# A change to a kernel

A Trainium2 kernel in raw Bass for eight cores. Each change is traced through the code before it is run; then its result is given, and at the end why.

## The inputs

From the reference program:

~~~python
D_MODEL = 1024
BATCH = 8
SEQ = 2048
DEPTH = 1
DEC_BATCH = 128
DEC_SEQ = 4
PAST_LEN = 16384
PAGE_SIZE = 128
N_META = 16
MIX_W = D_MODEL
POOL_W = MIX_W // 2
CONV_W = MIX_W - POOL_W
POOL_WINDOWS = (2, 4, 8, 16)
N_POOL_GROUPS = len(POOL_WINDOWS)
POOL_GC = POOL_W // N_POOL_GROUPS
POOL_BUF = max(POOL_WINDOWS) - 1
CONV_K = 3
D_FF = 2816
EPS = 1e-6
kernel_name = "hybrid_pool_shortconv_convffn_step"
def setup_inputs(seed: int = 0) -> dict:
    key = jax.random.key(seed)
    ks = jax.random.split(key, 20)
    n = jax.random.normal
    f32 = jnp.float32
    return {
        "x_prompt": n(ks[0], (BATCH, SEQ, D_MODEL), f32),
        "x_sample": n(ks[1], (DEC_BATCH, DEC_SEQ, D_MODEL), f32),
        "state_pool": n(ks[2], (DEPTH, DEC_BATCH, POOL_BUF, POOL_W), f32),
        "state_conv": n(ks[3], (DEPTH, DEC_BATCH, CONV_K - 1, CONV_W), f32),
        "state_ffn": n(ks[4], (DEPTH, DEC_BATCH, CONV_K - 1, 2 * D_FF), f32),
        "meta_tokens": n(ks[5], (N_META, D_MODEL), f32),
        "norm_mix": 1.0 + 0.05 * n(ks[6], (DEPTH, D_MODEL), f32),
        "w_in": n(ks[7], (DEPTH, D_MODEL, POOL_W + 3 * CONV_W), f32) * D_MODEL ** -0.5,
        "w_pool": n(ks[8], (DEPTH, N_POOL_GROUPS, POOL_GC, POOL_GC), f32) * POOL_GC ** -0.5,
        "pool_scale": 1.0 + 0.1 * n(ks[9], (DEPTH, POOL_W), f32),
        "conv_w": n(ks[10], (DEPTH, CONV_K, CONV_W), f32) * CONV_K ** -0.5,
        "w_out": n(ks[11], (DEPTH, MIX_W, D_MODEL), f32) * MIX_W ** -0.5,
        "norm_ffn": 1.0 + 0.05 * n(ks[12], (DEPTH, D_MODEL), f32),
        "w_up": n(ks[13], (DEPTH, D_MODEL, 2 * D_FF), f32) * D_MODEL ** -0.5,
        "ffn_conv_w": n(ks[14], (DEPTH, CONV_K, 2 * D_FF), f32) * CONV_K ** -0.5,
        "ffn_conv_b": 0.02 * n(ks[15], (DEPTH, 2 * D_FF), f32),
        "w_down": n(ks[16], (DEPTH, D_FF, D_MODEL), f32) * D_FF ** -0.5,
        "norm_final": 1.0 + 0.05 * n(ks[17], (D_MODEL,), f32),
    }
~~~

## The kernel

This version passes the check below. Parts that the changes do not touch are left out, as marked.

~~~python
from contextlib import ExitStack
import numpy as np
import concourse.bass as bass
import concourse.mybir as mybir
from concourse.bass_utils import run_bass_kernel_spmd
F32 = mybir.dt.float32
BF16 = mybir.dt.bfloat16
AF = mybir.ActivationFunctionType
ALU = mybir.AluOpType
D = 1024
NCORES = 8
SEQ = 2048
NMETA = 16
NSEQ = 16
DSEQ = 4
NPAD = 4
SOFF = NMETA + NPAD
NSM = SOFF + NSEQ * DSEQ
NQ = NSM // 4
DFF = 2816
NFF = 22
EPS = 1e-6
NST = 4
TW = 512
WINDOWS = (2, 4, 8, 16)
NSLOT = 8 + NFF
# ... lines 27 to 29 left out
NW = 4
NX = 5
C_G1, C_G2, C_PS, C_CW, C_FW, C_FB, NCST = 0, 8, 16, 20, 32, 164, 208
# ... lines 33 to 36 left out
    def __init__(self, eng, fn, deps, dsem, idx):
        self.eng = eng
        self.fn = fn
        self.deps = deps
        self.dsem = dsem
        self.idx = idx
        self.pos = None
        self.sig = None
        self.signal = False
class Prog:
    def __init__(self):
        self.ops = []
        self.last_writer = {}
        self.readers = {}
    def op(self, eng, fn, reads=(), writes=(), dsem=None):
# ... lines 52 to 69 left out
    def emit(self, nc, final_wait_ops=()):
# ... lines 71 to 98 left out
        with ExitStack() as es:
# ... lines 100 to 103 left out
            def run_stream(ename, eng):
                waited = {}
                for o in streams[ename]:
                    need = {}
                    for d in o.deps:
# ... lines 109 to 111 left out
                        if p.dsem is None and p.eng == o.eng and (o.eng == "pe" or o.pos - p.pos > SAME_ENG_DIST):
# ... lines 113 to 121 left out
                    if o.sig is not None:
                        ins.then_inc(sems[o.sig[0]], 16 if o.dsem is not None else 1)
# ... lines 124 to 144 left out
def build_nc():
    nc = bass.Bass("TRN2", target_bir_lowering=False)
    def din(name, shape):
        return nc.dram_tensor(name, shape, F32, kind="ExternalInput").ap()
    def dout(name, shape):
        return nc.dram_tensor(name, shape, F32, kind="ExternalOutput").ap()
    xp = din("xp", [SEQ, D])
# ... lines 152 to 155 left out
    w_pool = din("w_pool", [128, 512])
    cst = din("cst", [128, NCST])
# ... lines 158 to 169 left out
    P = Prog()
    finals = []
    with ExitStack() as es:
# ... lines 173 to 176 left out
        wslot = [sb(f"wslot{i}", [128, 8, 256], BF16)[:] for i in range(NW)]
        w_out_sb = sb("w_out_sb", [128, 8, D], BF16)
        w_down_sb = sb("w_down_sb", [128, NFF, D], BF16)
# ... lines 180 to 187 left out
        xrot = [sb(f"xrot{i}", [128, D]) for i in range(2)]
        hbuf = [sb(f"hbuf{i}", [128, D], BF16) for i in range(3)]
        hT = sb("hT", [128, 8, TW], BF16)
        aT = sb("aT", [128, 8, TW], BF16)
        actT = sb("actT", [128, NFF, TW], BF16)
# ... lines 193 to 195 left out
        def sm(shape, keys, dt=F32):
# ... lines 197 to 223 left out
        Um = [sm([31], [("Um", i), "zeros"]) for i in range(2)]
        Um.append(gfin_sb[:, 974:1005])
        Am = [[sm([31], [("smscr", 0)]) for i in range(2)], [gfin_sb[:, 608 + i * 31:639 + i * 31] for i in range(2)]]
        GCs = sm([NSM], ["GCs"])
        Xcv = [sm([NQ, 6], [("XcvN", i), ("XcvH", i), "zeros"]) for i in range(2)]
        Tcs = [sm([NQ, 4], [("Tcs", i)]) for i in range(2)]
        hTs = sm([8, NSM], ["hTs"], BF16)
        aTs = sm([8, NSM], [("aTs", k) for k in range(8)], BF16)
# ... lines 232 to 238 left out
        rs_all = sb("rs_all", [128, 64])
        Usave = sb("Usave", [128, 4, 15])
# ... lines 241 to 252 left out
        U = [carve(527) for _ in range(2)]
        AB = [carve(527) for _ in range(2)]
        GC = [carve(512)]
        CV = [carve(514) for _ in range(2)]
        TT = [carve(512) for _ in range(2)]
        assert off <= ARENA
# ... lines 259 to 265 stand in the diff
        TRF = [TR[i][:].rearrange("p a b -> p (a b)").bitcast(F32) for i in range(2)]
        NG = len(G)
        gctr = [0]
        trctr = [0]
# ... lines 270 to 272 left out
        def galloc(nref=1):
            assert gfree, "out of PSUM banks (program-order allocation)"
            i = gfree.pop(0)
            gref[i] = nref
            return i
        def gdone(i):
            gref[i] -= 1
            assert gref[i] >= 0
            if gref[i] == 0:
                gfree.append(i)
        def gk(g):
            return ("G", g)
        def gt(g):
            return ("Gt", g)
        def sub(g, k):
            return G[g][:, k * NSM:(k + 1) * NSM]
        S1T = ["arS1_dve", "arS1_pe", "arS1_pool"]
        S3T = ["arS3_act", "arS3_pool"]
# ... lines 291 to 296 stand in the diff
        x1_first = [True]
        def xr_of(s, i):
            return (4 * s + i) % NX
        def load_x1(s, i):
            r = xr_of(s, i)
            r0 = (s * 4 + i) * 128
            extra = []
            if r == NX - 1 and x1_first[0]:
                x1_first[0] = False
                extra = alias_keys_x
            P.op("sp", lambda e: e.dma_start(out=x1[r], in_=xp[r0:r0 + 128, :]),
                 writes=[("x1", r)] + extra, dsem=f"D_x1_{r}")
        load_x1(0, 0)
        P.op("sp", lambda e: e.dma_start(out=cst_sb[:], in_=cst[:, :]), writes=["cst"], dsem="D_cst")
# ... lines 311 to 321 stand in the diff
        def load_gfin():
            P.op("sp", lambda e: e.dma_start(out=gfin_sb[:], in_=gfin[:, :]), writes=["gfin", ("smscr", 1), ("Um", 2), ("UsN", 2), ("UsH", 2)], dsem="D_gfin")
# ... lines 324 to 336 left out
        def mk_ident():
            t = gfin_sb[:, 0:128]
            P.op("pool", lambda e: e.memset(t, 0.0), writes=["gfin"])
# ... lines 340 to 346 stand in the diff
        for q in range(4):
            res_dma(w_out_sb[:, 2 * q:2 * q + 2, :].rearrange("p a b -> p (a b)"),
                    w_out[:, q * 2 * D:(q + 1) * 2 * D], [("wo", 2 * q), ("wo", 2 * q + 1)], f"D_wout{q}")
# ... lines 350 to 365 stand in the diff
            while plan:
                kind, i = plan[-1]
                if upto is not None and kind == "w" and i >= upto:
                    return
                if kind == "r":
                    plan.pop()
                    dst, src, key, name = resident[i]
                    P.op("pool", lambda e, dst=dst, src=src: e.dma_start(out=dst, in_=src), writes=key, dsem=name)
                    continue
                if not free_slots:
                    return
                plan.pop()
# ... lines 378 to 384 stand in the diff
                P.op("pool", lambda e, slot=slot, t=t: e.dma_start(
                    out=wslot[slot].rearrange("p a b -> p (a b)"), in_=w_str[t, :, :]),
                    reads=[("x1", W_AFTER_X[i])] if i in W_AFTER_X else [], writes=[("W", slot)] + extra, dsem=f"D_w{slot}")
        wuse = [0]
        def next_weights():
            wi = wuse[0]
# ... lines 391 to 396 stand in the diff
            n = nctr[0]
# ... lines 398 to 408 left out
            P.op("act", lambda e: e.activation(out=rs_all[0:nrows, n:n + 1], in_=ss_all[0:nrows, n:n + 1], func=AF.Sqrt,
                                               scale=1.0 / D, bias=epst[0:nrows, :]),
                 reads=[("ss", n), "epst"], writes=[("rs", n)])
            return n
        def norm_recip(n, nrows):
            P.op("dve", lambda e: e.reciprocal(out=rs_all[0:nrows, n:n + 1], in_=rs_all[0:nrows, n:n + 1]),
                 reads=[("rs", n)], writes=[("rs", n)])
        class Steps:
            def __init__(self, *fns):
                self.fns = list(fns)
            def step(self):
                self.fns.pop(0)()
# ... lines 421 to 430 stand in the diff
                         reads=list(srckeys) + [("rs", n)], writes=[hk])
# ... lines 432 to 453 left out
        def v3(ap, b=4):
            return ap.rearrange("p (a b) -> p a b", b=b)
# ... lines 456 to 462 left out
        def load_xrot(s, i):
# ... lines 464 to 477 stand in the diff
                    ins = e.matmul(out_ap, lhsT=wslot[slot][:, k, half * 128:(half + 1) * 128],
                                   rhs=rhsT[:, k, c0:c0 + ncols], start=(k == 0), stop=(k == nk - 1))
                return ins
            P.op("pe", f, reads=[("W", slot)] + rhs_keys, writes=[g] if isinstance(g, tuple) else [gk(g), gt(g)])
# ... lines 482 to 572 stand in the diff
                P.op("pool", lambda e: e.tensor_copy(out=us[:, :, 0:15], in_=stp_sb[:, j, :, :]),
# ... lines 574 to 578 left out
                si = 0
                while m < W:
                    lo = 15 - (W - 2 * m)
# ... lines 582 to 597 left out
                def comb_op():
                    P.op("dve", comb, reads=[("smscr", sc), ("Um", b), ("UsN", b), "invcnt"],
# ... lines 600 to 652 stand in the diff
                def hist(e):
# ... lines 654 to 664 left out
                P.op("dve", lambda e: e.scalar_tensor_tensor(out=t[:], in0=x[:, :, 2:6], scalar=cc(C_CW + 3 * j + 2),
# ... lines 666 to 692 stand in the diff
            for gi in range(0, nk, per):
                ks = korder[gi:gi + per]
                def f(e, ks=ks, gi=gi):
                    for n, k in enumerate(ks):
                        first = (gi + n == 0)
# ... lines 698 to 703 left out
        def resid(dst, nrows, dkey, ga, gb):
# ... lines 705 to 710 left out
            gdone(gb)
# ... lines 712 to 724 stand in the diff
                P.op("pe", lambda e, h=h: e.matmul(G[gab[h]][:, :], lhsT=w_pool_sb[:, g, :],
                                                   rhs=w_out_sb[:, g, h * 512:(h + 1) * 512], start=True, stop=True),
                     reads=[("wpool", g), ("wo", g)], writes=[gk(gab[h]), gt(gab[h])])
            P.op("act", lambda e: e.activation(out=w_out_sb[:, g, 0:512], in_=G[gab[0]][:, :], func=AF.Copy),
                 reads=[gk(gab[0])], writes=[("wo", g), gt(gab[0])])
            P.op("act", lambda e: e.activation(out=w_out_sb[:, g, 512:1024], in_=G[gab[1]][:, :], func=AF.Copy),
                 reads=[gk(gab[1])], writes=[("wo", g), gt(gab[1])])
            gdone(gab[0])
            gdone(gab[1])
        WDOWN_KEYS = [("wdown", q) for q in range(11)]
        def mm_part(lhsT_of_k, lkey_of_k, nrows, wsb, wkeys, ks, first, last, ga, gb):
            def f(e):
                for n, k in enumerate(ks):
                    st, sp = first and n == 0, last and n == len(ks) - 1
                    e.matmul(G[ga][0:nrows, :], lhsT=lhsT_of_k(k), rhs=wsb[:, k, 0:512], start=st, stop=sp)
# ... lines 740 to 747 stand in the diff
            r = xr_of(s, i)
            resid(x1[r], 128, ("x1", r), *gab)
            hb, hk = next_hb()
# ... lines 751 to 757 stand in the diff
            ks = S2_KORDER[:5]
            mm_part(lambda k: aTs[:, k, 0:NSM], lambda k: ("aTs", k), NSM, w_out_sb, WOUT_KEYS, ks, True, False, ga, gb)
            mid()
            ks = S2_KORDER[5:]
# ... lines 762 to 768 left out
        def stage3(s, hook=None):
            small = (s == 0)
# ... lines 771 to 839 left out
            for j in range(NFF):
# ... lines 841 to 855 left out
                if small and j == 1:
# ... lines 857 to 863 left out
                    gsm = small_mm(nslot)
# ... lines 865 to 867 left out
                gsm = None
                if j + 1 < NFF:
                    nslot = next_weights()
                    if small:
# ... lines 872 to 878 stand in the diff
            xi = j % 2
# ... lines 880 to 917 left out
        def final_norm_store(dst, nrows, dkey, junk, junkkey, out_ap, src_rows, dsem):
            n = norm_stats(dst[0:nrows, :], nrows, junk, junkkey, [dkey])
            def out():
# ... lines 921 to 925 left out
                finals.append(P.op("sp", lambda e: e.dma_start(out=out_ap, in_=dst[lo:hi, :]), reads=[dkey], dsem=dsem))
            return out
        def s4_mm(i, ks, first, last, gab):
            mm_part(lambda k: actT[:, k, i * 128:(i + 1) * 128], lambda k: ("actT", k, i), 128, w_down_sb, WDOWN_KEYS,
                    ks, first, last, *gab)
        def s4_post(s, i, gab):
            r = xr_of(s, i)
            resid(x1[r], 128, ("x1", r), *gab)
            r0 = (s * 4 + i) * 128
            hb, hk = next_hb(False)
            return final_norm_store(x1[r], 128, ("x1", r), hb[:, :], hk, yp[r0:r0 + 128, :], (0, 128), f"D_y_{r}")
        ALLK = list(range(NFF))
        def s4_block(s, i):
            gab = (galloc(), galloc())
            s4_mm(i, ALLK, True, True, gab)
            return lambda: s4_post(s, i, gab)
        def s4_last(s, i):
# ... lines 943 to 973 left out
            for h, eng in ((0, "sp"), (1, "act")):
# ... lines 975 to 979 left out
                finals.append(P.op(eng, lambda e, hs_=hs_: e.dma_start(out=yp[r0:r0 + 128, hs_], in_=x[:, hs_]),
                                   reads=[kk], dsem=f"D_yl{h}"))
        def s4_small():
            ga, gb = galloc(), galloc()
            mm_tok(lambda k: actTs[:, k, 0:NSM], lambda k: ("actTs", k), NSM, w_down_sb, WDOWN_KEYS, ALLK, 1, ga, gb)
            resid(xs_sb, NSM, "xs", ga, gb)
            return final_norm_store(xs_sb, NSM, "xs", hs[0:NSM, :], "hs", ys[:, :], (SOFF, NSM), "D_ys")
        def window(s):
# ... lines 988 to 1020 left out
            gab = (galloc(), galloc())
            s4_mm(3, ALLK[0:8], True, False, gab)
            n2[3].step()
            n2[2].step()
            s4_mm(3, ALLK[8:16], False, False, gab)
# ... lines 1026 to 1036 stand in the diff
            finals.append(P.op("sp", lambda e: e.dma_start(out=o_pool_p[:, :], in_=Usave[:].rearrange("p a b -> p (a b)")),
                               reads=[("Usave", j) for j in range(4)], dsem="D_o1"))
            finals.append(P.op("sp", lambda e: e.dma_start(out=o_conv_p[:, :], in_=CVsave[:].rearrange("p a b -> p (a b)")),
                               reads=[("CVsave", j) for j in range(4)], dsem="D_o2"))
            finals.append(P.op("sp", lambda e: e.dma_start(out=o_ffn_p[:, :], in_=OFp[:].rearrange("p a b -> p (a b)")),
                               reads=[("OFp", c) for c in range(44)], dsem="D_o3"))
# ... lines 1043 to 1052 left out
        def keep_busy(n):
            def f(e):
                for _ in range(n):
                    ins = e.matmul(G[5][:, 0:128], lhsT=ident[:], rhs=ident[:], start=True, stop=True)
                return ins
            P.op("pe", f, reads=["ident"], writes=[gk(5), gt(5)])
        keep_busy(48)
        nb = [norm1_block(0, 0), norm1_block(0, 1)]
        nb[0].step()
        nb[1].step()
        nb[0].step()
        keep_busy(8)
# ... lines 1065 to 1108 stand in the diff
            if j == 0:
                n2.append(s2_small_post(*gab_s))
# ... lines 1111 to 1128 stand in the diff
                for i in range(2):
                    s4_mm(i, ALLK[0:NFF - 3], True, False, gabs[i])
                for i in range(2):
                    for k in ALLK[NFF - 3:]:
                        s4_mm(i, [k], False, k == NFF - 1, gabs[i])
                    s4_post(s, i, gabs[i])()
# ... lines 1135 to 1143 stand in the diff
        P.emit(nc, final_wait_ops=finals)
    return nc
# ... lines 1146 to 1148 left out
def kernel(x_prompt, x_sample, state_pool, state_conv, state_ffn, meta_tokens,
# ... lines 1150 to 1155 left out
    cst = np.zeros((128, NCST), np.float32)
# ... lines 1157 to 1167 left out
    for i, pair in enumerate(S1_PAIRS_G):
        for h, (kind, j) in enumerate(pair):
# ... lines 1170 to 1212 left out
    return tuple(np.ascontiguousarray(o.astype(np.float32)) for o in outs)
~~~

## The check

Each version is built for the chip and then run in the instruction-level simulator with its race detector on. The run must end, and the outputs must be finite and agree with the reference within bounds. A version can fail by a data race, a semaphore race, a deadlock, NaN or inf, wrong values, a read of memory that it has not written, or a refusal by the build. The simulator fills memory that was never written with NaN and refuses most reads of bytes that still belong to an earlier tile. The race detector takes semaphore waits and drains, with what follows from them, as order. Queue order serves between TensorE's matmuls and transposes, except in the row-tile case below; on another engine it does not order a compute instruction's write after an earlier compute instruction's read, whatever the distance. It also counts as data races, when nothing orders them, two engines on one PSUM bank and 32-partition quadrant, reads included; two matmuls from different row tiles of one tiling mode into one bank and quadrant; and two Pool instructions in which different Q7 cores both read or both write the same 16 partitions, the cores being counted from each operand's start partition. A wait on an engine's compute instruction covers its earlier compute instructions. Most reads of SBUF or PSUM bytes last written under another tensor's name are refused, padding included.

## Change 1, to the kernel above

~~~diff
--- before.py
+++ after.py
@@ -259,7 +259,24 @@
         NT1P = 5
         T1p = [arena[:, i * 1028:(i + 1) * 1028].rearrange("p (h n) -> p h n", h=2) for i in range(NT1P)]
         assert NT1P * 1028 <= ARENA
-        wp_f32 = actT[:, 0:2, :].rearrange("p a b -> p (a b)").bitcast(F32)
+        wp_f32 = actT[:, 16:18, :].rearrange("p a b -> p (a b)").bitcast(F32)
+        def wd_f32(q0, q1):
+            return w_down_sb[:, 2 * q0:2 * q1, :].rearrange("p a b -> p (a b)").bitcast(F32)
+        xt1 = [wd_f32(5, 6), wd_f32(6, 7)]
+        scr = wd_f32(7, 11)
+        U2 = [scr[:, 0:527], scr[:, 527:1054]]
+        AB2 = [scr[:, 1054:1581], scr[:, 1581:2108]]
+        GC2 = [scr[:, 2108:2620]]
+        TT2 = [scr[:, 2620:3132], scr[:, 3132:3644]]
+        T1SET = dict(U=U2, AB=AB2, GC=GC2, TT=TT2, tag="2", wd=[("wdown", q) for q in range(7, 11)])
+        def hT_of(s):
+            if s < 2:
+                return actT[:, 8 * s:8 * s + 8, :], lambda i, s=s: [("actT", j, i) for j in range(8 * s, 8 * s + 8)]
+            return hT, lambda i: [("hT", i)]
+        def aT_of(s):
+            if s == 1:
+                return hT, lambda k, i: ("hT", i)
+            return aT, lambda k, i: ("aT", k, i)
         EsV = Esave[:].rearrange("p (h c) t -> p h c t", h=2)
         G = [psum(f"G{i}", [128, TW]) for i in range(6)]
         TR = [psum(f"TR{i}", [128, 8, 128], BF16) for i in range(2)]
@@ -291,6 +308,8 @@
         def cc(col):
             return cst_sb[:, col:col + 1]
         wslot += [sm_arena[:, r * D:(r + 1) * D].bitcast(BF16).rearrange("p (a b) -> p a b", b=256) for r in range(1, 8)]
+        wslot += [w_down_sb[:, 2 * q:2 * q + 2, :].rearrange("p a b -> p (a b)").rearrange("p (a b) -> p a b", b=256)
+                  for q in range(1, 5)]
         alias_keys = {NW + r - 1: sm_keys(r * D, (r + 1) * D) for r in range(1, 8)}
         alias_keys_x = sm_keys(0, D)
         x1 = [x1b[:, i, :] for i in range(4)] + [sm_arena[:, 0:D]]
@@ -311,11 +330,21 @@
         for i in range(1, 4):
             load_x1(0, i)
         P.op("sp", lambda e: e.dma_start(out=xs_sb[0:NSM, :], in_=xsm[:, :]), writes=["xs"], dsem="D_xs")
+        def t1_src(i):
+            if i < 2:
+                return xrot[i][:], [("xrot", i)]
+            return xt1[i - 2], [("wdown", 3 + i)]
+        def load_t1(i):
+            dst, keys = t1_src(i)
+            P.op("sp", lambda e: e.dma_start(out=dst, in_=xp[(4 + i) * 128:(5 + i) * 128, :]),
+                 reads=[("W", 1)], writes=keys, dsem=f"D_xt1_{i}")
         def load_states_s1():
+            for i in range(4):
+                load_t1(i)
             P.op("sp", lambda e: e.dma_start(out=stc_sb.rearrange("p a b c -> p (a b c)"), in_=st_conv[:, :]),
                  writes=[("stc", j) for j in range(4)], dsem="D_stc")
             P.op("sp", lambda e: e.dma_start(out=stp_sb.rearrange("p a b c -> p (a b c)"), in_=st_pool[:, :]),
-                 reads=[("W", 1)], writes=[("stp", j) for j in range(4)], dsem="D_stp")
+                 writes=[("stp", j) for j in range(4)], dsem="D_stp")
         def load_states_s3():
             P.op("sp", lambda e: e.dma_start(out=stf_sb.rearrange("p a b c -> p (a b c)"), in_=st_ffn[:, :]),
                  reads=[("aT", 5, 0)], writes=[("stf", c) for c in range(44)], dsem="D_stf")
@@ -340,7 +369,9 @@
             P.op("pool", lambda e: e.affine_select(out=t, in_=t, pattern=[[-1, 128]], compare_op=ALU.not_equal, fill=1.0,
                                                    base=0, channel_multiplier=1), reads=["gfin"], writes=["gfin"])
             P.op("pool", lambda e: e.tensor_copy(out=ident[:], in_=t), reads=["gfin"], writes=["ident"])
-        wplan = [t for _ in range(NST) for t in range(NSLOT)]
+        wplan = list(range(NSLOT)) + list(range(8, NSLOT))
+        for _ in range(NST - 2):
+            wplan += list(range(NSLOT))
         resident = []
         def res_dma(dst, src, key, name):
             resident.append((dst, src, key, name))
@@ -350,16 +381,17 @@
         for q in range(11):
             res_dma(w_down_sb[:, 2 * q:2 * q + 2, :].rearrange("p a b -> p (a b)"),
                     w_down[:, q * 2 * D:(q + 1) * 2 * D], [("wdown", q)], f"D_wdown{q}")
-        RES_AFTER = {3: (0, 1), 5: (2,), 7: (3,), 11: (4, 5, 6, 7, 8, 9, 10), 16: (11,), 20: (12,), 25: (13,),
-                     29: (14,)}
+        RES_AFTER = {3: (0, 1), 5: (2, 3), 7: (4,), 13: (9,), 15: (10,), 17: (11,), 20: (12,), 23: (13,), 26: (14,)}
+        TMP0 = NW + 7
+        TMP_RES = {TMP0 + i: 5 + i for i in range(4)}
         W_AFTER_X = {0: 0, 1: 2}
         plan = []
         for wi in range(len(wplan)):
             plan.append(("w", wi))
             plan += [("r", r) for r in RES_AFTER.get(wi, ())]
-        assert [i for k, i in plan if k == "r"] == list(range(len(resident)))
+        assert sorted([i for k, i in plan if k == "r"] + list(TMP_RES.values())) == list(range(len(resident)))
         plan.reverse()
-        free_slots = list(range(NW))
+        free_slots = list(range(NW)) + list(TMP_RES)
         slot_of = {}
         alias_done = set()
         def pump(upto=None):
@@ -378,7 +410,7 @@
                 slot = free_slots.pop(0)
                 slot_of[i] = slot
                 extra = []
-                if slot >= NW and slot not in alias_done:
+                if NW <= slot < TMP0 and slot not in alias_done:
                     alias_done.add(slot)
                     extra = alias_keys[slot]
                 t = wplan[i]
@@ -391,6 +423,10 @@
             wuse[0] += 1
             return slot_of[wi]
         def release(slot):
+            if slot in TMP_RES:
+                dst, src, key, name = resident[TMP_RES[slot]]
+                P.op("pool", lambda e: e.dma_start(out=dst, in_=src), writes=key + [("W", slot)], dsem=name)
+                return
             free_slots.append(slot)
             pump()
         def norm_stats(src, nrows, junk, junkkey, srckeys, power=False):
@@ -421,10 +457,16 @@
             def __call__(self):
                 while self.fns:
                     self.step()
-        def norm_transpose(src, nrows, srckeys, hb, hk, dstT, col0, gcol, dstkeys, power=False):
+        def norm_transpose(src, nrows, srckeys, hb, hk, dstT, col0, gcol, dstkeys, power=False, act_scale=False):
             hbv = hb[0:nrows, :]
             n = norm_stats(src, nrows, hbv, hk, srckeys, power)
             def scale():
+                if act_scale:
+                    if not power:
+                        norm_recip(n, nrows)
+                    P.op("act", lambda e: e.activation(out=hbv, in_=src, func=AF.Copy, scale=rs_all[0:nrows, n:n + 1]),
+                         reads=list(srckeys) + [("rs", n)], writes=[hk])
+                    return
                 if power:
                     P.op("dve", lambda e: e.tensor_scalar(out=hbv, in0=src, scalar1=rs_all[0:nrows, n:n + 1],
                                                           scalar2=None, op0=ALU.mult),
@@ -464,14 +506,17 @@
             b = 4 * s + i
             P.op("sp", lambda e: e.dma_start(out=xrot[b % 2][:], in_=xp[b * 128:b * 128 + 128, :]),
                  writes=[("xrot", b % 2)], dsem=f"D_xrot{b % 2}")
-        def norm1_block(s, i, power=False):
+        def norm1_block(s, i, power=False, act_scale=False):
             if s == 0:
-                src, sk = x1[i], ("x1", i)
+                src, sk = x1[i], [("x1", i)]
+            elif s == 1:
+                src, sk = t1_src(i)
             else:
                 b = 4 * s + i
-                src, sk = xrot[b % 2][:], ("xrot", b % 2)
+                src, sk = xrot[b % 2][:], [("xrot", b % 2)]
             hb, hk = next_hb()
-            return norm_transpose(src, 128, [sk], hb, hk, hT, i * 128, C_G1, [("hT", i)], power)
+            dst, keys = hT_of(s)
+            return norm_transpose(src, 128, sk, hb, hk, dst, i * 128, C_G1, keys(i), power, act_scale)
         def mm_feat(slot, half, rhsT, rhs_keys, ncols, out_ap, g, nk=8, c0=0):
             def f(e):
                 for k in range(nk):
@@ -482,91 +527,100 @@
         S1_PAIRS = S1_PAIRS_G
         POST_RANK = {("u", False): 0, ("u", True): 0, ("gb", True): 1, ("v", True): 2, ("gc", True): 3, ("gc", False): 1,
                      ("gb", False): 2}
-        U_AT = ({3: (1, 1, 4), 2: (2, 2, 5), 1: (4, 4, 8), 0: (7, 7, 8)}, {3: (0,), 2: (1,), 1: (4,), 0: (7,)})
-        def stage1(s, mid=None):
-            small = (s == 0)
-            hkeys = [("hT", i) for i in range(4)]
-            slots = {}
-            hold = []
-            head = {}
-            if small:
-                for pi in range(2):
-                    head[pi] = (next_weights(), [galloc(), galloc()])
-                slot, gg = head[0]
-                for c0 in (0, 256):
-                    for half in range(2):
-                        mm_feat(slot, half, hT, [("hT", c0 // 128), ("hT", c0 // 128 + 1)], 256,
-                                G[gg[half]][:, c0:c0 + 256], gg[half], c0=c0)
-                mid()
-                slot, gg = head[1]
+        U_AT = ({3: (2.5, 1, 4), 2: (3, 2, 5), 1: (4, 4, 8), 0: (7, 7, 8)}, {3: (1,), 2: (2,), 1: (4,), 0: (8,)},
+                {3: (0,), 2: (1,), 1: (4,), 0: (7,)})
+        T0SET = dict(U=U, AB=AB, GC=GC, TT=TT, tag="", wd=[])
+        class Stage1:
+            def __init__(self, s):
+                self.s = s
+                self.small = (s == 0)
+                self.bs = T1SET if s == 1 else T0SET
+                self.src, keys = hT_of(s)
+                self.keys = keys
+                self.hkeys = [k for i in range(4) for k in keys(i)]
+                self.slots = {}
+                self.hold = []
+                self.banks = {}
+                self.pi = 0
+            def cols(self, pi, slot, c0, c1):
+                if pi not in self.banks:
+                    self.banks[pi] = [galloc(), galloc()]
+                gg = self.banks[pi]
+                ks = [k for i in range(c0 // 128, c1 // 128) for k in self.keys(i)]
                 for half in range(2):
-                    mm_feat(slot, half, hT, hkeys, TW, G[gg[half]][:, :], gg[half])
-            for pi, pair in enumerate(S1_PAIRS):
-                if pi in head:
-                    slot, gg = head[pi]
-                    gsm = galloc(2)
-                else:
-                    slot = next_weights()
-                    gsm = galloc(2) if small else None
-                if pi not in head:
-                    gg = [galloc(), galloc()]
-                    for half in range(2):
-                        mm_feat(slot, half, hT, hkeys, TW, G[gg[half]][:, :], gg[half])
+                    mm_feat(slot, half, self.src, ks, c1 - c0, G[gg[half]][:, c0:c1], gg[half], c0=c0)
+            def smalls(self, slot):
+                i = trctr[0] % 2
+                trctr[0] += 1
+                for half in range(2):
+                    mm_feat(slot, half, hTs, ["hTs"], NSM, TRF[i][:, half * NSM:(half + 1) * NSM], ("TR", i))
+                return i
+            def pair(self, slot, free):
+                s, small, bs, pi = self.s, self.small, self.bs, self.pi
+                self.pi += 1
+                pair = S1_PAIRS[pi]
+                if pi not in self.banks:
+                    self.cols(pi, slot, 0, TW)
+                gg = self.banks[pi]
+                gsm = self.smalls(slot) if small else None
                 for half, (kind, j) in enumerate(pair):
-                    slots[(kind, j)] = (gg[half], gsm, half)
-                if small:
-                    for half in range(2):
-                        mm_feat(slot, half, hTs, ["hTs"], NSM, sub(gsm, half), gsm)
-                release(slot)
+                    self.slots[(kind, j)] = (gg[half], gsm, half)
+                if free:
+                    release(slot)
+                if bs["tag"]:
+                    self.flush(pi)
                 for half, (kind, j) in sorted(enumerate(pair), key=lambda t: POST_RANK[t[1][0], "v" in (pair[0][0], pair[1][0])]):
-                    g = slots[(kind, j)][0]
+                    g = self.slots[(kind, j)][0]
                     if kind == "u":
-                        main_u_out(j, g)
+                        main_u_out(j, g, bs)
                         rest = small_u(j, gsm, half) if small else None
-                        fin_u = main_u(s, j, g)
-                        at = U_AT[min(s, 1)][j]
-                        hold.append((at[0], fin_u))
+                        fin_u = main_u(s, j, g, bs)
+                        at = U_AT[min(s, 2)][j]
+                        self.hold.append((at[0], fin_u))
                         if small:
                             cell = []
-                            hold.append((at[1], lambda rest=rest, cell=cell: cell.append(rest())))
-                            hold.append((at[2], lambda cell=cell: cell[0]()))
+                            self.hold.append((at[1], lambda rest=rest, cell=cell: cell.append(rest())))
+                            self.hold.append((at[2], lambda cell=cell: cell[0]()))
                     elif kind == "gc":
-                        gc_out(g, gsm if small else None, half)
+                        gc_out(g, gsm if small else None, half, bs)
                     elif kind == "v":
                         rest = small_cv(j, gsm, half) if small else None
-                        main_cv(s, j, g)
+                        main_cv(s, j, g, bs)
                         if rest is not None:
                             rest()
                     elif kind == "gb":
                         bj = j % 2
-                        P.op("dve", lambda e, g=g, j=j, bj=bj: e.tensor_tensor(
-                            out=aT[:, 4 + j, :], in0=G[g][:, :], in1=TT[bj], op=ALU.mult),
-                            reads=[gk(g), ("TT", bj)], writes=[("aT", 4 + j, i) for i in range(4)] + [gt(g), "arS1_dve"])
+                        dst, dk = aT_of(s)
+                        P.op("dve", lambda e, g=g, j=j, bj=bj, dst=dst: e.tensor_tensor(
+                            out=dst[:, 4 + j, :], in0=G[g][:, :], in1=bs["TT"][bj], op=ALU.mult),
+                            reads=[gk(g), ("TT" + bs["tag"], bj)] + bs["wd"],
+                            writes=[dk(4 + j, i) for i in range(4)] + [gt(g), "arS1_dve"])
                         gdone(g)
                         if small:
                             P.op("dve", lambda e, gsm=gsm, half=half, j=j, bj=bj: e.tensor_tensor(
-                                out=v3(aTs[:, 4 + j, :]), in0=v3(sub(gsm, half)), in1=Tcs[bj][:], op=ALU.mult),
-                                reads=[gk(gsm), ("Tcs", bj)], writes=[("aTs", 4 + j), gt(gsm)])
-                            gdone(gsm)
-                if small and pi == 1:
-                    scale_wpool()
-                if small and pi in (4, 5):
-                    fold(2 * pi - 8)
-                    fold(2 * pi - 7)
-                for fn in [f for (at, f) in hold if at == pi]:
+                                out=v3(aTs[:, 4 + j, :]), in0=v3(subT(gsm, half)), in1=Tcs[bj][:], op=ALU.mult),
+                                reads=[("TR", gsm), ("Tcs", bj)], writes=[("aTs", 4 + j), ("TRt", gsm)])
+                if not bs["tag"]:
+                    self.flush(pi)
+            def flush(self, pi):
+                for fn in [f for (at, f) in self.hold if at == pi]:
                     fn()
-            return [f for (at, f) in hold if at >= len(S1_PAIRS)]
+        def stage1(s):
+            st = Stage1(s)
+            for _ in S1_PAIRS:
+                st.pair(next_weights(), True)
+        def subT(i, half):
+            return TRF[i][:, half * NSM:(half + 1) * NSM]
         def small_u(j, gsm, half):
             W = WINDOWS[j]
             b = (0, 2, 1, 0)[j]
             sc = j % 2
             um, us = Um[b], Us[b]
-            sp_ap = sub(gsm, half)
+            sp_ap = subT(gsm, half)
             P.op("act", lambda e: e.activation(out=um[:, 15:31], in_=sp_ap[:, 0:16], func=AF.Copy),
-                 reads=[gk(gsm), "zeros"], writes=[("Um", b), gt(gsm)])
+                 reads=[("TR", gsm), "zeros"], writes=[("Um", b), ("TRt", gsm)])
             P.op("act", lambda e: e.activation(out=us[:, :, 15:19], in_=v3(sp_ap[:, SOFF:NSM]), func=AF.Copy),
-                 reads=[gk(gsm)], writes=[("UsN", b), gt(gsm)])
-            gdone(gsm)
+                 reads=[("TR", gsm)], writes=[("UsN", b), ("TRt", gsm)])
             P.op("act", lambda e: e.activation(out=Usave[:, j, :], in_=um[:, 16:31], func=AF.Copy),
                  reads=[("Um", b)], writes=[("Usave", j)])
             def rest():
@@ -600,53 +654,62 @@
                          writes=[("smscr", sc), ("aTs", j)])
                 return comb_op
             return rest
-        def main_u_out(j, g):
+        def main_u_out(j, g, bs):
             b = j % 2
-            u = U[b]
+            u, tag = bs["U"][b], bs["tag"]
             P.op("act", lambda e: e.activation(out=u[:, 15:527], in_=G[g][:, :], func=AF.Copy),
-                 reads=[gk(g)] + S3T, writes=[("UN", b), gt(g)])
+                 reads=[gk(g)] + S3T + bs["wd"], writes=[("UN" + tag, b), gt(g)])
             gdone(g)
-        def main_u(s, j, g):
+        def main_u(s, j, g, bs):
             W = WINDOWS[j]
             b = j % 2
-            u = U[b]
+            u, tag, ab = bs["U"][b], bs["tag"], "AB" + bs["tag"]
+            dst_a, dk = aT_of(s)
             P.op("act", lambda e: e.activation(out=u[:, 0:15], in_=Usave[:, j, :], func=AF.Copy),
-                 reads=[("Usave", j)] + S3T, writes=[("UH", b)])
+                 reads=[("Usave", j)] + S3T, writes=[("UH" + tag, b)])
             P.op("act", lambda e: e.activation(out=Usave[:, j, :], in_=u[:, 512:527], func=AF.Copy),
-                 reads=[("UN", b)], writes=[("Usave", j), "arS1_pool"])
-            def sums():
+                 reads=[("UN" + tag, b)], writes=[("Usave", j), "arS1_pool"])
+            uk = [("UH" + tag, b), ("UN" + tag, b)]
+            cell = [u]
+            def adds():
                 cur = u
                 m = 1
                 si = 0
                 while m < W:
                     lo = 15 - (W - 2 * m)
-                    dst = AB[si % 2]
-                    P.op("dve", lambda e, cur=cur, dst=dst, m=m, lo=lo: e.tensor_tensor(
+                    dst = bs["AB"][si % 2]
+                    P.op("pool" if tag else "dve", lambda e, cur=cur, dst=dst, m=m, lo=lo: e.tensor_tensor(
                         out=dst[:, lo:527], in0=cur[:, lo:527], in1=cur[:, lo - m:527 - m], op=ALU.add),
-                        reads=[("UH", b), ("UN", b), "AB"] + S3T, writes=["AB", "arS1_dve"])
+                        reads=uk + [ab] + S3T + bs["wd"], writes=[ab] + ([] if tag else ["arS1_dve"]))
                     cur = dst
                     m *= 2
                     si += 1
-                P.op("dve", lambda e, cur=cur: e.scalar_tensor_tensor(
-                    out=aT[:, j, :], in0=cur[:, 15:527], scalar=1.0 / W, in1=u[:, 15:527], op0=ALU.mult, op1=ALU.subtract),
-                    reads=["AB", ("UN", b)] + S3T, writes=[("aT", j, i) for i in range(4)] + ["arS1_dve"])
+                cell[0] = cur
+            def sums():
+                if not tag:
+                    adds()
+                cur = cell[0]
+                P.op("dve", lambda e: e.scalar_tensor_tensor(
+                    out=dst_a[:, j, :], in0=cur[:, 15:527], scalar=1.0 / W, in1=u[:, 15:527], op0=ALU.mult,
+                    op1=ALU.subtract),
+                    reads=[ab, ("UN" + tag, b)] + S3T + bs["wd"], writes=[dk(j, i) for i in range(4)] + ["arS1_dve"])
+            if tag:
+                adds()
             return sums
-        def gc_out(g, gsm, half):
-            P.op("act", lambda e: e.activation(out=GC[0], in_=G[g][:, :], func=AF.Copy),
-                 reads=[gk(g)] + S3T, writes=["GC", gt(g)])
+        def gc_out(g, gsm, half, bs):
+            P.op("act", lambda e: e.activation(out=bs["GC"][0], in_=G[g][:, :], func=AF.Copy),
+                 reads=[gk(g)] + S3T + bs["wd"], writes=["GC" + bs["tag"], gt(g)])
             gdone(g)
             if gsm is not None:
-                P.op("act", lambda e: e.activation(out=GCs[:, :], in_=sub(gsm, half), func=AF.Copy),
-                     reads=[gk(gsm)], writes=["GCs", gt(gsm)])
-                gdone(gsm)
+                P.op("act", lambda e: e.activation(out=GCs[:, :], in_=subT(gsm, half), func=AF.Copy),
+                     reads=[("TR", gsm)], writes=["GCs", ("TRt", gsm)])
         def small_cv(j, g_v, h_v):
             b = j % 2
             x = Xcv[b]
             t = Tcs[b]
-            v_ap = sub(g_v, h_v)
+            v_ap = subT(g_v, h_v)
             P.op("dve", lambda e: e.tensor_tensor(out=x[:, :, 2:6], in0=v3(v_ap), in1=v3(GCs[:, :]), op=ALU.mult),
-                 reads=[gk(g_v), "GCs"], writes=[("XcvN", b), gt(g_v)])
-            gdone(g_v)
+                 reads=[("TR", g_v), "GCs"], writes=[("XcvN", b), ("TRt", g_v)])
             P.op("act", lambda e: e.activation(out=CVsave[:, j, :], in_=x[:, 3, 4:6], func=AF.Copy),
                  reads=[("XcvN", b)], writes=[("CVsave", j)])
             def rest():
@@ -666,27 +729,28 @@
                                                               in1=t[:], op0=ALU.mult, op1=ALU.add),
                      reads=[("XcvN", b), ("Tcs", b)], writes=[("Tcs", b)])
             return rest
-        def main_cv(s, j, g_v):
+        def main_cv(s, j, g_v, bs):
             b = j % 2
             cv = CV[b]
-            t = TT[b]
-            gcb = GC[0]
+            t = bs["TT"][b]
+            gcb = bs["GC"][0]
+            tk = ("TT" + bs["tag"], b)
             P.op("act", lambda e: e.activation(out=cv[:, 0:2], in_=CVsave[:, j, :], func=AF.Copy),
                  reads=[("CVsave", j)] + S3T, writes=[("CVH", b)])
             P.op("dve", lambda e: e.tensor_tensor(out=cv[:, 2:514], in0=G[g_v][:, :], in1=gcb, op=ALU.mult),
-                 reads=[gk(g_v), "GC"] + S3T, writes=[("CVN", b), gt(g_v), "arS1_dve"])
+                 reads=[gk(g_v), "GC" + bs["tag"]] + S3T + bs["wd"], writes=[("CVN", b), gt(g_v), "arS1_dve"])
             gdone(g_v)
             P.op("act", lambda e: e.activation(out=CVsave[:, j, :], in_=cv[:, 512:514], func=AF.Copy),
                  reads=[("CVN", b)], writes=[("CVsave", j), "arS1_pool"])
             P.op("dve", lambda e: e.tensor_scalar(out=t, in0=cv[:, 0:512], scalar1=cc(C_CW + 3 * j), scalar2=None,
                                                   op0=ALU.mult),
-                 reads=[("CVN", b), ("CVH", b), "cst"] + S3T, writes=[("TT", b)])
+                 reads=[("CVN", b), ("CVH", b), "cst"] + S3T + bs["wd"], writes=[tk])
             P.op("dve", lambda e: e.scalar_tensor_tensor(out=t, in0=cv[:, 1:513], scalar=cc(C_CW + 3 * j + 1), in1=t,
                                                           op0=ALU.mult, op1=ALU.add),
-                 reads=[("CVN", b), ("CVH", b), ("TT", b)], writes=[("TT", b)])
+                 reads=[("CVN", b), ("CVH", b), tk] + bs["wd"], writes=[tk])
             P.op("dve", lambda e: e.scalar_tensor_tensor(out=t, in0=cv[:, 2:514], scalar=cc(C_CW + 3 * j + 2), in1=t,
                                                           op0=ALU.mult, op1=ALU.add),
-                 reads=[("CVN", b), ("TT", b)], writes=[("TT", b), "arS1_dve"])
+                 reads=[("CVN", b), tk] + bs["wd"], writes=[tk, "arS1_dve"])
         def mm_tok(lhsT_of_k, lkey_of_k, nrows, wsb, wkeys, korder, ngrp, ga, gb):
             nk = len(korder)
             per = (nk + ngrp - 1) // ngrp
@@ -712,13 +776,13 @@
         S2_KORDER = [4, 5, 3, 2, 6, 1, 7, 0]
         WOUT_KEYS = [("wo", k) for k in range(8)]
         def load_wpool():
-            P.op("sp", lambda e: e.dma_start(out=wp_f32, in_=w_pool[:, :]), reads=[("W", 1)], writes=[("actT", 0, i) for i in range(4)]
-                 + [("actT", 1, i) for i in range(4)], dsem="D_wpool")
+            P.op("sp", lambda e: e.dma_start(out=wp_f32, in_=w_pool[:, :]), writes=[("actT", 16, i) for i in range(4)]
+                 + [("actT", 17, i) for i in range(4)], dsem="D_wpool")
         def scale_wpool():
             for g in range(4):
                 P.op("act", lambda e, g=g: e.activation(out=w_pool_sb[:, g, :], in_=wp_f32[:, g * 128:(g + 1) * 128],
                                                         func=AF.Copy, scale=cc(C_PS + g)),
-                     reads=[("actT", 0, 0), "cst"], writes=[("wpool", g)])
+                     reads=[("actT", 16, 0), ("actT", 17, 0), "cst"], writes=[("wpool", g)])
         def fold(g):
             gab = (galloc(), galloc())
             for h in range(2):
@@ -740,8 +804,9 @@
                     ins = e.matmul(G[gb][0:nrows, :], lhsT=lhsT_of_k(k), rhs=wsb[:, k, 512:1024], start=st, stop=sp)
                 return ins
             P.op("pe", f, reads=[lkey_of_k(k) for k in ks] + list(wkeys), writes=[gk(ga), gk(gb), gt(ga), gt(gb)])
-        def s2_mm(i, ks, first, last, gab):
-            mm_part(lambda k: aT[:, k, i * 128:(i + 1) * 128], lambda k: ("aT", k, i), 128, w_out_sb,
+        def s2_mm(s, i, ks, first, last, gab):
+            src, key = aT_of(s)
+            mm_part(lambda k: src[:, k, i * 128:(i + 1) * 128], lambda k: key(k, i), 128, w_out_sb,
                     [("wo", k) for k in ks],
                     ks, first, last, *gab)
         def s2_post(s, i, gab):
@@ -751,7 +816,7 @@
             return norm_transpose(x1[r], 128, [("x1", r)], hb, hk, aT, i * 128, C_G2, [("aT", k, i) for k in range(8)])
         def s2_block(s, i):
             gab = (galloc(), galloc())
-            s2_mm(i, S2_KORDER, True, True, gab)
+            s2_mm(s, i, S2_KORDER, True, True, gab)
             return s2_post(s, i, gab)
         def s2_small_mm(mid):
             ga, gb = galloc(), galloc()
@@ -872,7 +937,7 @@
                         gsm = small_mm(nslot)
                 release(slot)
                 post(j, gs, gsm)()
-                if small:
+                if hook is not None:
                     hook(j)
             prev_tail()
         def small_bufs(j):
@@ -1026,11 +1091,49 @@
             n2[3].step()
             s4_mm(3, ALLK[16:NFF], False, True, gab)
             return lambda: s4_post(s, 3, gab)()
-        def sample_state_outputs():
+        def window0():
+            s = 0
+            g2 = (galloc(), galloc())
+            s2_mm(1, 0, S2_KORDER, True, True, g2)
+            n2 = [s2_post(1, 0, g2)]
+            gabs = [(galloc(), galloc()) for _ in range(2)]
+            for i in range(2):
+                s4_mm(i, ALLK[0:NFF - 3], True, False, gabs[i])
+                if i == 0:
+                    n2[0].step()
+            for i in range(2):
+                for k in ALLK[NFF - 3:]:
+                    s4_mm(i, [k], False, k == NFF - 1, gabs[i])
+                s4_post(s, i, gabs[i])()
+                load_x1(1, i + 1)
+            n2[0].step()
+            s4_block(s, 2)()()
+            load_x1(1, 3)
+            s4_small()()
+            free_slots.extend(range(NW, NW + 7))
+            pump()
+            for i in range(1, 4):
+                n2.append(s2_block(1, i))
+                if i >= 2:
+                    n2[i - 1].step()
+                if i >= 3:
+                    n2[i - 2].step()
+            load_xrot(2, 0)
+            load_xrot(2, 1)
+            gab = (galloc(), galloc())
+            s4_mm(3, ALLK[0:8], True, False, gab)
+            n2[3].step()
+            n2[2].step()
+            s4_mm(3, ALLK[8:16], False, False, gab)
+            n2[3].step()
+            s4_mm(3, ALLK[16:NFF], False, True, gab)
+            return lambda: s4_post(s, 3, gab)()
+        def sample_state_outputs_s1():
             finals.append(P.op("sp", lambda e: e.dma_start(out=o_pool_s[:, :], in_=stp_sb.rearrange("p a b c -> p (a b c)")),
                                reads=[("stp", j) for j in range(4)], dsem="D_o4"))
             finals.append(P.op("sp", lambda e: e.dma_start(out=o_conv_s[:, :], in_=stc_sb.rearrange("p a b c -> p (a b c)")),
                                reads=[("stc", j) for j in range(4)], dsem="D_o5"))
+        def sample_state_outputs():
             finals.append(P.op("sp", lambda e: e.dma_start(out=o_ffn_s[:, :], in_=stf_sb.rearrange("p a b c -> p (a b c)")),
                                reads=[("stf", c) for c in range(44)], dsem="D_o6"))
         def prompt_state_outputs():
@@ -1065,44 +1168,85 @@
         nb.append(norm1_block(0, 2))
         nb[2].step()
         nb[1].step()
-        keep_busy(8)
+        nb[2].step()
         nb.append(norm1_block(0, 3))
         nb[3].step()
-        nb[2].step()
+        S, T = Stage1(0), Stage1(1)
+        ws = [next_weights()]
+        S.cols(0, ws[0], 0, 256)
+        S.cols(0, ws[0], 256, 384)
         nb[3].step()
+        S.cols(0, ws[0], 384, 512)
         nbs = norm_transpose(xs_sb[0:NSM, :], NSM, ["xs"], hs, "hs", hTs, 0, C_G1, ["hTs"])
         nbs.step()
-        after = stage1(0, nbs)
+        ws.append(next_weights())
+        S.cols(1, ws[1], 0, 512)
+        nbs.step()
+        S.pair(ws[0], False)
+        nt = [norm1_block(1, i) for i in range(2)]
+        nt[0].step()
+        nt[1].step()
+        S.pair(ws[1], False)
+        def S_main(pi):
+            ws.append(next_weights())
+            S.cols(pi, ws[pi], 0, TW)
+        def S_pair():
+            if S.pi not in S.banks:
+                S_main(S.pi)
+            S.pair(ws[S.pi], False)
+        def T_pair():
+            T.pair(ws[T.pi], True)
+        S_main(2)
+        nt[0].step()
+        nt[1].step()
+        nt += [norm1_block(1, i, act_scale=True) for i in range(2, 4)]
+        nt[2].step()
+        nt[3].step()
+        S_main(3)
+        S_pair()
+        nt[2].step()
+        nt[3].step()
+        S.flush(2.5)
+        scale_wpool()
+        S_pair()
+        S_pair()
+        for i in range(3):
+            T_pair()
+            fold(i)
+            S_pair()
+        S.flush(8)
+        sample_state_outputs_s1()
         load_states_s3()
-        load_xrot(1, 0)
-        load_xrot(1, 1)
-        n2 = []
-        gab = (galloc(), galloc())
-        for k in S2_KORDER:
-            s2_mm(0, [k], k == S2_KORDER[0], k == S2_KORDER[-1], gab)
-        n2.append(s2_post(0, 0, gab))
-        for i in range(1, 4):
-            n2.append(s2_block(0, i))
-            n2[i - 1].step()
-            if i == 1:
-                for fn in after:
-                    fn()
-            if i >= 2:
-                n2[i - 2].step()
+        load_x1(1, 0)
+        T_pair()
+        fold(3)
+        T_pair()
+        n2 = [s2_block(0, 0)]
+        T_pair()
+        n2.append(s2_block(0, 1))
+        n2[0].step()
+        T_pair()
+        n2[0].step()
+        n2.append(s2_block(0, 2))
+        n2[1].step()
+        n2.append(s2_block(0, 3))
+        n2[1].step()
+        n2[2].step()
+        T_pair()
         load_gfin()
         gab_s = s2_small_mm(n2[2].step)
         n2[3].step()
+        T.flush(8)
         n1s = {}
         def n1_start(i):
-            n1s[i] = norm1_block(1, i, True)
+            n1s[i] = norm1_block(2, i, True, True)
         def n1_scale(i):
             n1s[i].step()
-            if i < 2:
-                load_xrot(1, i + 2)
+            load_xrot(2 if i < 2 else 3, (i + 2) % 4)
         def n1_turn(i):
             n1s[i].step()
         N1_AT = {}
-        for i, j0 in ((0, 2), (1, 3), (2, 8), (3, 9)):
+        for i, j0 in ((0, 2), (1, 4), (2, 9), (3, 11)):
             for fn, dj in ((n1_start, 0), (n1_scale, 2), (n1_turn, 4)):
                 N1_AT.setdefault(j0 + dj, []).append((fn, i))
         def s3_hook(j):
@@ -1111,18 +1255,17 @@
                 n2[3]()
             elif j == 1:
                 n2[4]()
+        def n1_hook(j):
             for fn, i in N1_AT.get(j, ()):
                 fn(i)
         for s in range(NST):
             last = (s == NST - 1)
-            if 0 < s < NST - 2:
-                load_xrot(s + 2, 0)
-                load_xrot(s + 2, 1)
             if s == 0:
                 stage3(0, s3_hook)
                 sample_state_outputs()
-            else:
-                stage3(s)
+                window0()()
+                continue
+            stage3(s, n1_hook if s == 1 else None)
             if last:
                 prompt_state_outputs()
                 gabs = [(galloc(), galloc()) for _ in range(2)]
@@ -1135,9 +1278,6 @@
                 s4_block(s, 2)()()
                 s4_last(s, 3)
                 continue
-            if s == 0:
-                load_xrot(2, 0)
-                load_xrot(2, 1)
             stage1(s + 1)
             post3 = window(s)
             post3()
~~~

### Trace

1. Hunks in order.
- `wp_f32` moves to `actT[:,16:18]`. `xt1` and `scr` are f32 views of `w_down_sb`. `hT_of` and `aT_of` pick `actT` and `hT`.
- Four weight slots are added over w_down chunks q=1..4.
- `load_t1` is added, and `stp` loses its wait on W 1.
- `wplan` drops the second pass over stage-1 weights. `RES_AFTER`, `TMP_RES` and `release` change.
- `norm_transpose` gains `act_scale`, and `norm1_block` gains an s==1 source.
- `Stage1` becomes a class. Small results go to `TRF`, and T's window adds go to Pool.
- `s2_mm` takes s, `hook` is generalised, and `window0` is new.
- State outputs are split, the start schedule interleaves S and T, and the xrot loads move.

2. View sizes. `wd_f32(5,6)` is 2*1024 bf16 = 1024 f32, one x row. `scr` is 8*1024/2 = 4096 f32, and its last view ends at 3644. `actT[:,16:18]` is 1024 bf16 = 512 f32, which matches `w_pool`. A TMP slot is 2048 bf16 = 8*256. All are views of one named tensor, so no foreign-name read arises.

3. Weight plan. Resident indices are w_out 0..3 and w_down q at 4+q. `RES_AFTER` gives 0..4 and 9..14; `TMP_RES` gives slot 11..14 -> 5..8, which is q=1..4, exactly the bytes of those slots. The assert over 15 residents holds. Eight free slots take w0..w7 in slots 0,1,2,3,11,12,13,14.

4. Can a slot be released before S has used it? S passes `free=False`; T releases. T pair 0 comes after S pair 4, T1 after S5, T2 after S6 and T3 after S7. T0..T3 release slots 0..3 and load w8..w11. T4..T7 release 11..14, and `writes=key + [("W", slot)]` waits on both PE readers. Stage 3 of s=0 then starts with w8. `wplan` supplies 8+22, 22, 30, 30 tiles, matching use.
The first pump calls are in lines left out; they must issue w2..w4 before any release, and this is not visible.

5. Do w_down chunks 5..10 load over live scratch? Chunk 5 follows w13 in the plan, so it needs a release inside stage3(0), after every T pair. The nt blocks read `("wdown",5)` and `("wdown",6)`, and T ops list `bs["wd"]` as reads, so the DMA waits for them. Chunk 10 follows w26, issued well before window0.

6. PSUM banks, six available. `S.cols(0)` 2, `S.cols(1)` 4, pair 0 leaves 2, pair 1 leaves 0. `S_main(2)` and `S_main(3)` reach 4, and the next two S pairs return to 0. Later each T, S or fold takes 2 and frees 2. In window0 g2 is freed by `s2_post`, then gabs hold 4. `assert gfree` is never met.

7. Small results in TR: columns are 2*84 = 168 of 512. The second half's `start=True` clears bits after the first half's group is complete, and nothing accumulates further there. Readers use `("TR", i)` and write `("TRt", i)`, so ACT and DVE are serialised on the bank, and a later PE write waits for readers of TR. Every read of `subT` occurs within its pair; `rest` of cv does not read it. Safe by those keys.

8. Deferred sums in S. j=3 uses `U[1]` and is flushed at 2.5, explicitly before S pair 3; j=2 uses `U[0]` and is flushed at 3. Is `U[1]` overwritten by j=1 first? `S1_PAIRS_G` is left out; old slots (1 -> 4, 0 -> 7) allow u1 no later than pair 4. The explicit 2.5 fits u1 in pair 3. Small combs at 8 are reached by `S.flush(8)`.

9. Deferred sums in T. `flush(pi)` precedes the pair's evacuations, so j=3 at 1, j=2 at 2, j=1 at 4. With u1 in pair 3 the hold exists when flush(4) runs; in pair 4 it would be lost. Pair 3 again fits. `AB2` is written by Pool at the u pair and consumed by the DVE at the next listed flush, before another u's adds. j=0 is finished by `T.flush(8)` before stage 3.

10. Pool adds: fp32 `tensor_tensor` on SBUF, start partition 0, no PSUM. Each add reads and writes key `AB2`, so neighbours at short distance wait. For W=16, lo=1 and reads begin at 0, which `UH2` wrote. ACT rewriting U2 waits for Pool and DVE via `UH2`/`UN2`.

11. State carried from S to T: `Usave` and `CVsave` are read and written inside each pair, and S pair p precedes T pair p throughout. CV is shared, but it is consumed at once under its keys, and stage 3 waits on `arS1_dve` and `arS1_pool`.

12. T writes its mixer output to `hT`; `hT_of(0)` and `hT_of(1)` live in `actT` 0..15, so `hT` is free. Window0 reads `hT` before the stage3(1) hooks write it for s=2. Stage3(0) overwrites `actT` only after T's matmuls, by keys. The pool weight in 16 and 17 is consumed by `scale_wpool` first.

13. `load_x1(1, 0)` is r=4, `sm_arena[:, 0:D]`, now before stage3(0). Does a stage-3 small buffer lie there? The layout is mostly left out. The pool and conv state outputs are now issued just before this load, and stp has 4*16*15 = 960 columns and stc 128. Keys from `alias_keys_x` order the overwrite after the output DMA. Not fully provable.

14. window0 rows: `load_x1(1,1)` r=0, `(1,2)` r=1, `(1,3)` r=2, each after its s4 post; block 3 stays at r=3. Steps for n2[0..3] are two each. hbuf rotation by 3: nb3 reuses hb0 after nb0's turn; nt2 and nt3 follow the turns of nt0 and nt1.

15. xrot: window0 loads (2,0) and (2,1); scales at j=4 and 6 load (2,2) and (2,3); scales at 11 and 13 load (3,0) and (3,1). Buffer parities match, and every load follows its reader in program order. `act_scale` with power skips the reciprocal, as power did before.

16. Deadlock: every op depends only on earlier program-order ops and each stream keeps that order, so no cycle forms.

17. Weighing: no printed line shows a fault. The riskiest access is the early x1 load into the small arena, covered by `alias_keys_x` and the moved state outputs. Next is the flush table with the unseen pair list, then the unseen first pump. The forecast is a pass.

Verdict before the run: it passes the check (chance of passing: 77 in 100).

### Result

The version passed the check. It also gave the right result on a Trainium2 chip.

## Why change 1 passed

A near version failed with a data race:

~~~text
PsumBankConflict: PSUM bank conflict (core 0): DVE READ(TR0) and the earlier Activation READ(TR0) both use PSUM bank 6, partitions 0-31, and nothing orders them: the earlier instruction is Activation instruction #28 and engine DVE is only synchronized with Activation instructions through #23.
Prior Instruction I-4481 : ACT Activation out=[dt.float32@sm_arena_set+1279:[[8192, 128], [19, 16], [1, 4]]] in=[dt.float32@TR0_set+104:[[512, 128], [1, 64]], 0, 1, 0] func=ActivationFunctionType.Copy  update:S[E_act]++1
[cut]
~~~

From that version to this one (the hunks that bear on the fault; 9 others are left out):

~~~diff
--- before.py
+++ after.py
@@ -591,6 +600,7 @@
                             P.op("dve", lambda e, gsm=gsm, half=half, j=j, bj=bj: e.tensor_tensor(
                                 out=v3(aTs[:, 4 + j, :]), in0=v3(subT(gsm, half)), in1=Tcs[bj][:], op=ALU.mult),
-                                reads=[("TR", gsm), ("Tcs", bj)], writes=[("aTs", 4 + j)])
-                self.flush(pi)
+                                reads=[("TR", gsm), ("Tcs", bj)], writes=[("aTs", 4 + j), ("TRt", gsm)])
+                if not bs["tag"]:
+                    self.flush(pi)
             def flush(self, pi):
                 for fn in [f for (at, f) in self.hold if at == pi]:
@@ -609,7 +619,7 @@
             sp_ap = subT(gsm, half)
             P.op("act", lambda e: e.activation(out=um[:, 15:31], in_=sp_ap[:, 0:16], func=AF.Copy),
-                 reads=[("TR", gsm), "zeros"], writes=[("Um", b)])
+                 reads=[("TR", gsm), "zeros"], writes=[("Um", b), ("TRt", gsm)])
             P.op("act", lambda e: e.activation(out=us[:, :, 15:19], in_=v3(sp_ap[:, SOFF:NSM]), func=AF.Copy),
-                 reads=[("TR", gsm)], writes=[("UsN", b)])
+                 reads=[("TR", gsm)], writes=[("UsN", b), ("TRt", gsm)])
             P.op("act", lambda e: e.activation(out=Usave[:, j, :], in_=um[:, 16:31], func=AF.Copy),
                  reads=[("Um", b)], writes=[("Usave", j)])
@@ -693,5 +703,5 @@
             if gsm is not None:
                 P.op("act", lambda e: e.activation(out=GCs[:, :], in_=subT(gsm, half), func=AF.Copy),
-                     reads=[("TR", gsm)], writes=["GCs"])
+                     reads=[("TR", gsm)], writes=["GCs", ("TRt", gsm)])
         def small_cv(j, g_v, h_v):
             b = j % 2
@@ -700,5 +710,5 @@
             v_ap = subT(g_v, h_v)
             P.op("dve", lambda e: e.tensor_tensor(out=x[:, :, 2:6], in0=v3(v_ap), in1=v3(GCs[:, :]), op=ALU.mult),
-                 reads=[("TR", g_v), "GCs"], writes=[("XcvN", b)])
+                 reads=[("TR", g_v), "GCs"], writes=[("XcvN", b), ("TRt", g_v)])
             P.op("act", lambda e: e.activation(out=CVsave[:, j, :], in_=x[:, 3, 4:6], func=AF.Copy),
                  reads=[("XcvN", b)], writes=[("CVsave", j)])
~~~

In stage 1 of s=0, ACT and DVE both read one small-result bank, since `smalls` puts both halves (2*84 = 168 columns) into one `TRF[i]`. The skill page on PSUM says two engines on the same bank and quadrant collide, read against read included. Read keys alone give no order between readers. What gives it here is that every reader of `subT` also writes `("TRt", gsm)`, so each one waits for the previous one.

The near version lacked that key in `small_u`, `gc_out`, `small_cv` and the `gb` product. Its message names an ACT copy from `TR0_set+104` with 64 elements. That is 84 + `SOFF` 20, the `us` copy of half 1, racing with a DVE read of TR0. The DVE instruction is not printed. It is likely `small_cv` or the `gb` product of the same pair, because a later use of TR0 would begin with a PE write of `("TR", i)` that waits for the readers. DVE was synchronised only through ACT #23, and the copy is #28.

In the kernel before the change the small results sat in `G` banks and each reader wrote `gt(gsm)`. The near diff changes the schedule too, but the four key hunks supply the missing edge. Each hunk alone: not run.

The trace in hindsight. Step 7 decided it: `("TRt", i)` serialises ACT and DVE on the bank. Step 17 ranks the early x1 load as riskiest and does not name this one. Step 5 is false in one detail: it says that T ops list `bs["wd"]` as reads, but the two ACT copies in `main_u` (into `u[:, 0:15]` and out of `u[:, 512:527]`) touch `U2` without those keys. The first is covered by the Pool add that reads its `UH2` key and lists `bs["wd"]`; for the second the printed lines show no direct key against the w_down DMA. Steps 8 and 9 inferred the place of u1 from old slots, with `S1_PAIRS_G` unprinted. Steps 4, 13 and 14 rested on the unseen first pump, arena layout and `next_hb`. The pass settles those doubts for the checker, and the chip result was also right.

To carry over. When results move to another PSUM bank read by two engines, check that every reader also takes a key that orders it against the other engine's reads, because shared read keys alone leave them unordered.
